# A change to a kernel

A Trainium2 kernel in raw Bass. Each change is traced through the code before it is run; then its result is given, and at the end why.

## The inputs

From the reference program:

~~~python
D_MODEL = 1024
BATCH = 1
SEQ = 256
DEPTH = 2
N_A_LAYERS = DEPTH // 2
N_B_LAYERS = DEPTH - N_A_LAYERS
QB = 128
DA_HEAD_DIM = 64
DA_HEADS = D_MODEL // (2 * DA_HEAD_DIM)
DA_QK = DA_HEADS * 2 * DA_HEAD_DIM
DA_V = DA_HEADS * 2 * DA_HEAD_DIM
DA_IN = 2 * DA_QK + DA_V + DA_V
LAMBDA_INIT = tuple(0.8 - 0.6 * math.exp(-0.3 * l) for l in range(N_A_LAYERS))
SB_HEAD_DIM = 64
SB_HEADS = D_MODEL // SB_HEAD_DIM
SB_W = SB_HEADS * SB_HEAD_DIM
SB_IN = SB_W + SB_W
ROPE_THETA = 500000.0
ROT_DIM = DA_HEAD_DIM // 4
RMS_EPS = 1e-6
N_AB_LAYERS = (DEPTH + 1) // 2
N_C_LAYERS = DEPTH // 2
M_HEADS = 4
M_QK_DIM = 64
M_V_DIM = 128
M_CHUNK = 64
GATE_SOFTCAP = 15.0
G_HEADS = 4
G_K_DIM = 128
G_V_DIM = 128
G_CHUNK = 64
SHORT_CONV = 4
C_HEADS = 8
C_K_DIM = D_MODEL // C_HEADS
C_V_DIM = D_MODEL // C_HEADS
C_CHUNK = 32
D_FF = 2816
FFN_CONV = 3
EPS = 1e-6
M_QK = M_HEADS * M_QK_DIM
M_V = M_HEADS * M_V_DIM
G_QK = G_HEADS * G_K_DIM
G_V = G_HEADS * G_V_DIM
def setup_inputs(seed=0):
    out = dict(first_inputs(seed))
    for name, value in second_inputs(seed + 1).items():
        if name != "x":
            out[name + "_2"] = value
    return out
def setup_inputs(seed=0):
    import zlib
    import numpy as np
    out = dict(_drawn_inputs(seed))
    spreads = {}
    factors = {'a_q_norm': 3.567,
     'a_k_norm': 3.083,
     'a_lk2': 8.0,
     'a_subln': 2.781,
     'kv_norm': 4.094,
     'b_norm': 3.904,
     'norm_gains_2': 3.275,
     'ab_m_norm_2': 8.0,
     'ab_g_a_log_2': 8.0,
     'ab_g_dt_bias_2': 3.098,
     'ab_g_norm_2': 8.0,
     'c_lb_logits_2': 8.0,
     'c_norm_2': 8.0,
     'ffn_conv_b_2': 8.0}
    for name, (base, spread) in spreads.items():
        noise = np.random.default_rng([zlib.crc32(name.encode()), seed]).standard_normal(out[name].shape)
        drawn = base * np.exp(spread * noise) if base else spread * noise
        out[name] = __import__('jax').numpy.asarray(drawn.astype(out[name].dtype))
    for name, factor in factors.items():
        out[name] = (out[name] * factor).astype(out[name].dtype)
    return out
~~~

## The kernel

This version passes the check below. Parts that the changes do not touch are left out, as marked.

~~~python
import itertools
import math
import numpy as np
import concourse.bass as bass
from concourse import mybir
F32 = mybir.dt.float32
F32R = mybir.dt.float32r
I32 = mybir.dt.int32
ALU = mybir.AluOpType
ACT = mybir.ActivationFunctionType
AX = mybir.AxisListType
P = 128
D = 1024
S = 256
ST = S // P
KT = D // P
NC = 512
# ... lines 18 to 26 left out
NEG = -1.0e30
NEAR, FAR = 32, 5
HB = 64
PK = 2
PIECE = PK * NC
RAW, SPLIT, AHEAD = 6, 3, 2
SCR = 13312
# ... lines 34 to 42 left out
    assert at <= P
    ROW["conv_g"] = P
    for l in range(2):
        for i, name in enumerate(("tap0", "tap1", "tap2", "bias")):
            ROW[f"{name}_{l}"] = (2 + 2 * l + i // 2) * P + (i % 2) * 2 * FT
_rows()
CONST = {}
def _const():
    at = 0
    for name, n in [("causal_neg", P), ("cos", ST * ROT // 2), ("sin", ST * ROT // 2), ("upper", P),
                    ("after", P), ("sb_neg", P), ("neg_ones", P), ("ones", P), ("sb_mask", 3 * P), ("sb_bias", 3 * P),
                    ("levels", HB * (len(LEVELS) - 1)), ("ident64", HB), ("select", 4 * P), ("near", 16 * FAR), ("near_ident", NEAR)]:
        CONST[name] = (at, n)
        at += n
    return at
N_CONST = _const()
FIRST_CONST = CONST["upper"][0]
N_FIRST = P + KT
def constant_table():
    t = np.zeros((P, N_CONST), np.float32)
    r, c = np.arange(P)[:, None], np.arange(P)[None, :]
    def put(name, value):
        at, n = CONST[name]
        t[:, at:at + n] = value
    put("upper", r <= c)
    put("after", r > c)
    put("sb_neg", -(r >= c).astype(np.float32))
    put("neg_ones", -1.0)
    put("ones", 1.0)
    put("causal_neg", np.where(c <= r, 0.0, NEG))
    strict = (r < c).astype(np.float32)
    full = np.ones((P, P), np.float32)
    put("sb_mask", np.concatenate([strict, full, strict], 1))
    put("sb_bias", np.where(np.concatenate([strict, full, strict], 1) > 0, 0.0, NEG))
    rb, cb = r % HB, np.arange(HB)[None, :]
    put("levels", np.concatenate([(rb // (2 * n) == cb // (2 * n)) & (rb // n % 2 == 0) & (cb // n % 2 == 1)
                                  for n in LEVELS[:-1]], 1))
    put("ident64", rb == cb)
    half = ROT // 2
    inv = np.power(np.float32(ROPE_THETA), -np.arange(half, dtype=np.float32) / np.float32(half))
    ang = np.arange(S, dtype=np.float32)[:, None] * inv.astype(np.float32)[None, :]
    for name, f in (("cos", np.cos), ("sin", np.sin)):
        put(name, f(ang).astype(np.float32).reshape(ST, P, half).transpose(1, 0, 2).reshape(P, -1))
    sel = np.zeros((P, 4, P), np.float32)
    for h in range(4):
        sel[h, h] = 1.0
    put("select", sel.reshape(P, -1))
    near, c = np.arange(P)[:, None] % NEAR, np.arange(16)[None, :]
    put("near", np.concatenate([(near // (2 * n) == c // n) & (near // n % 2 == 0) for n in LEVELS[:FAR]], 1))
    put("near_ident", near == np.arange(NEAR)[None, :])
# ... lines 93 to 102 left out
HIDDEN = FFN_LAG + 2
def small_parameters(a):
    cols, par = np.zeros((P, 6 * P), np.float32), np.zeros((P, N_PAR), np.float32)
    def put(name, value):
        v = value.reshape(-1, P)
        cols[:, ROW[name]:ROW[name] + v.shape[0]] = v.T
    put("a_norm", a["a_norm"][0])
    put("kv_norm", a["kv_norm"])
    put("b_norm", a["b_norm"][0])
    put("subln", a["a_subln"][0])
    for l in range(2):
        put(f"n{l}0", a["norm_gains_2"][l, 0])
        put(f"n{l}2", a["norm_gains_2"][l, 2])
    put("m_norm", a["ab_m_norm_2"][0])
    put("g_norm", a["ab_g_norm_2"][0])
    put("c_norm", a["c_norm_2"][0])
    put("lb", a["c_lb_logits_2"])
    put("conv_m", a["ab_conv_m_2"][0])
    put("conv_g", a["ab_conv_g_2"][0])
    for l in range(2):
        for tap in range(3):
            put(f"tap{tap}_{l}", a["ffn_conv_w_2"][l, tap])
        put(f"bias_{l}", a["ffn_conv_b_2"][l])
# ... lines 126 to 128 left out
    for i, name in enumerate(("a_q_norm", "a_k_norm")):
        across("qk_gain", i * DA_DIM, a[name][0])
        par[:, PAR["qk_col"][0] + i] = np.tile(a[name][0], 2)
# ... lines 132 to 137 left out
    gates = np.concatenate([wab[:, AB_MG:AB_MG + 8], wab[:, AB_GAB:AB_GAB + 8]], 1)
    return cols, par, np.ascontiguousarray(gates.reshape(KT, P, 16).transpose(1, 0, 2).reshape(P, -1))
A_OUT = [(0, 0), (0, 1), (1, 0), (1, 1), (0, 2), (0, 3), (1, 2), (1, 3)]
A_FIRST = [(0, 0), (1, 0), (0, 1), (1, 1), (0, 2), (0, 3), (1, 2), (1, 3)]
def weight_pieces(a):
# ... lines 143 to 152 left out
    def up(l, j):
        w = a["ffn_w_up_2"][l].reshape(KT, P, 2, D_FF)[:, :, :, j * P:(j + 1) * P]
        for k in (0, KT // 2):
            pieces.append(w[k:k + KT // 2].transpose(1, 2, 0, 3))
# ... lines 157 to 182 left out
    return np.stack([p.reshape(P, PIECE) for p in pieces])
# ... lines 184 to 188 left out
class Engine:
    def __init__(self, nc, queue, name):
        self.queue, self.done, self.value = queue, nc.alloc_semaphore(f"{name}_done"), {}
        self.begin(Silent())
    def begin(self, q):
        self.q, self.count, self.met, self.turn = q, 0, {}, 0
    def mark(self, *step):
        self.count += 1
        if step:
            self.value[step] = self.count
        return 1
# ... lines 200 to 206 left out
def build(nc, a, out):
# ... lines 208 to 226 left out
    def over_big(name, at, *shape):
        return nc.alloc_sbuf_tensor_at(name, [P, *shape], F32R, offset=big_at + 4 * at)
    u_t = (sb("u_hi", KT, S, dt=F32R), over_scr("u_lo", SCR - 2048, KT, S))
    u2_t = (sb("u2_hi", KT, S, dt=F32R), over_scr("u2_lo", SCR - 4096, KT, S))
    y_t = (u2_t[0], u_t[1])
# ... lines 232 to 239 left out
    gate_w = sb("gate_w", KT, 16)
    psum = nc.alloc_psum_tensor("psum", [P, 8, NC], F32)
    def c_(name, lo=0, hi=None):
        at, n = CONST[name]
        return const[:, at + lo:at + (n if hi is None else hi)]
# ... lines 245 to 258 left out
    def tiny(*dims):
        n = int(np.prod(dims))
# ... lines 261 to 273 left out
    in_x = [nc.alloc_semaphore(f"in_x{kk}") for kk in range(KT // 2)]
# ... lines 275 to 279 left out
    def act_hi():
# ... lines 281 to 287 left out
        act.q.activation(w_hi[i % SPLIT][:, :], raw[i % RAW][:, :], ACT.Copy).then_inc(act.done, act.mark("hi", i))
    def dve_lo():
# ... lines 290 to 293 left out
        dve.wait_ge(act, "hi", i)
        dve.q.tensor_tensor(w_lo[i % SPLIT][:, :], raw[i % RAW][:, :], w_hi[i % SPLIT][:, :].bitcast(F32),
                            ALU.subtract).then_inc(dve.done, dve.mark("lo", i))
# ... lines 297 to 301 left out
    def mm(o, lhs, rhs, start=True, stop=True, loose=False):
        kw = {"skip_group_check": True} if loose else {}
        return pe.q.matmul(o, lhs, rhs, start=start, stop=stop, **kw)
    def mm3(o, lhs, rhs, start, stop):
        (lh, ll), (rh, rl) = lhs, rhs
        mm(o, lh, rh, start, False, True)
        mm(o, lh, rl, False, False, True)
        return mm(o, ll, rh, False, stop, True)
    def tr(o, src, n=P):
        return pe.q.transpose(o, src, ident[0:n, 0:n])
# ... lines 312 to 320 left out
    def pe_quarter(name, c, i, kind, src_t, u, pair, free=(), free1=(), first=False, between=None):
        banks = [2 * pair, 2 * pair + 1]
        n, s = pe_take()
        hi, lo = (view(w[s], 0, PK, NC) for w in (w_hi, w_lo))
# ... lines 325 to 329 left out
        for b in range(2):
# ... lines 331 to 335 left out
            for kk in range(PK):
                k = i * PK + kk
                if kind == "tokens":
                    last = mm3(psum[:, banks[b], :], [v[:, k, b * P:(b + 1) * P] for v in src_t],
                               (hi[:, kk, :], lo[:, kk, :]), k == 0, k == KT - 1)
                else:
                    if first:
                        pe.wait_ge(dve, u, "lo", i, kk)
                    for f in (2 * b, 2 * b + 1):
                        fs = slice(f * P, (f + 1) * P)
                        last = mm3(psum[:, banks[b], (f % 2) * S:(f % 2 + 1) * S], (hi[:, kk, fs], lo[:, kk, fs]),
                                   [v[:, k, :] for v in src_t], k == 0 and f % 2 == 0, k == KT - 1)
            if b == 1:
                last.then_inc(pe.done, pe.mark("used", n))
            elif i == KT // PK - 1:
                last.then_inc(pe.done, pe.mark("half0", name, c))
        if i == KT // PK - 1:
# ... lines 353 to 356 left out
    def token_products(n, i, t, src_t, bank):
        hi, lo = (view(w[n % SPLIT], 0, PK, NC) for w in (w_hi, w_lo))
        for kk in range(PK):
            k = i * PK + kk
            last = mm3(psum[:, bank, :], [v[:, k, t * P:(t + 1) * P] for v in src_t], (hi[:, kk, :], lo[:, kk, :]),
                       k == 0, k == KT - 1)
# ... lines 363 to 373 left out
    def act_token_half(name, c, dst, pair, norm=None):
# ... lines 375 to 379 left out
        act.q.activation(dst[:, 0], psum[:, 2 * pair, :], ACT.Copy, scale=scale).then_inc(
# ... lines 381 to 389 left out
    def act_feature_half(name, c, dst, pair, scale=1.0):
        act.wait_ge(pe, "half0", name, c)
        act.q.activation(dst[:, 0:2, :], psum[:, 2 * pair, :].rearrange("p (f t) -> p f t", f=2), ACT.Copy,
# ... lines 393 to 426 left out
    def pe_rms_row(name, bank, *free):
        pe.wait_ge(dve, "rms_diag", name)
        for step in free:
            pe.wait_ge(*step)
        for t in range(ST):
            last = mm(psum[:, bank, t * P:(t + 1) * P], c_("ones"), rms_diag[:, t, :])
        last.then_inc(pe.done, pe.mark("rms_row", name))
    def dve_rms_row(name, bank):
        dve.wait_ge(pe, "rms_row", name)
        dve.q.tensor_copy(rms_row, psum[:, bank, 0:S]).then_inc(dve.done, dve.mark("rms_row", name))
    def dve_feature_rms(name, c, dst, pair, scale, norm):
        dve.wait_ge(dve, "rms_row", norm)
        for b in range(2):
            dve.wait_ge(pe, f"half{b}", name, c)
            dve.q.scalar_tensor_tensor(dst[:, 2 * b:2 * b + 2, :],
                                       psum[:, 2 * pair + b, :].rearrange("p (f t) -> p f t", f=2), scale,
                                       rms_row.unsqueeze(1).broadcast_to([P, 2, S]), ALU.mult, ALU.mult).then_inc(
                dve.done, dve.mark(EV[b], name, c))
    def pe_feature(name, src, kk, ready, bank=None):
        b = 4 + kk if bank is None else bank
        for step in ready:
            pe.wait_ge(*step)
        for j in range(2):
            for t in range(ST):
                last = tr(psum[:, b, (j * ST + t) * P:(j * ST + t + 1) * P],
# ... lines 452 to 455 left out
    def act_first_features(name, dst, gain):
        act.wait_ge(pe, "turned", name, 0)
        for k in range(2):
            act.q.activation(dst[0][:, k, :], x_turned(k), ACT.Copy, scale=gain(k)).then_inc(
                act.done, act.mark("hi", name, 0, k))
    def dve_first_features(name, dst, gain):
        for k in range(2):
            dve.wait_ge(act, "hi", name, 0, k)
            dve.q.scalar_tensor_tensor(dst[1][:, k, :], x_turned(k), gain(k), dst[0][:, k, :].bitcast(F32), ALU.mult,
                                       ALU.subtract).then_inc(dve.done, dve.mark(name, "lo", 0, k))
        dve.also(name, "lo", 0)
    def act_feature(name, kk, dsts, turned=None, bank=None):
        b = 4 + kk if bank is None else bank
        act.wait_ge(pe, "turned", turned or name, kk)
        for (hi, lo), gain in dsts:
            for j in range(2):
                last = act.q.activation(hi[:, 2 * kk + j, :], psum[:, b, j * S:(j + 1) * S], ACT.Copy,
                                        scale=gain(2 * kk + j) if gain else 1.0)
        last.then_inc(act.done, act.mark("hi", name, kk))
    def dve_feature(name, kk, dsts, bank=None):
        b = 4 + kk if bank is None else bank
        dve.wait_ge(act, "hi", name, kk)
        for (hi, lo), gain in dsts:
            for j in range(2):
                k, x = 2 * kk + j, psum[:, b, j * S:(j + 1) * S]
                if gain:
                    last = dve.q.scalar_tensor_tensor(lo[:, k, :], x, gain(k), hi[:, k, :].bitcast(F32), ALU.mult,
                                                      ALU.subtract)
                else:
                    last = dve.q.tensor_tensor(lo[:, k, :], x, hi[:, k, :].bitcast(F32), ALU.subtract)
        last.then_inc(dve.done, dve.mark(name, "lo", kk))
    def pe_features(name, src, ready, free):
        for kk in range(KT // 2):
            pe_feature(name, src, kk, ready(kk) + free(kk))
    def act_features(name, dsts):
        for kk in range(KT // 2):
            act_feature(name, kk, dsts)
    def dve_features(name, dsts):
        for kk in range(KT // 2):
# ... lines 495 to 501 left out
        for step in ready:
# ... lines 503 to 507 left out
    def dve_head_norm(name, dst, o, gates, heads, sq, ready):
        sums, rstd = head_sums[name], head_rstd[name]
        for step in ready:
# ... lines 511 to 517 left out
        for t in range(ST):
            dve.wait_ge(dve, "gated", name, t)
            dve.q.tensor_tensor(dst[:, t], dst[:, t], rstd[:, t, :].unsqueeze(2).broadcast_to([P, heads, P]),
# ... lines 521 to 530 left out
    def pool_post_gain(layer, which, *ready):
        for step in ready:
            pool.wait_ge(*step)
        gain = a["norm_gains_2"][layer, which, :].rearrange("(a n) -> a n", a=1).broadcast_to([P, D])
# ... lines 535 to 554 left out
    def pe_a_first():
        pe.turn += 1
        hi, lo = (view(w[0], 0, PK, NC) for w in (w_hi, w_lo))
# ... lines 558 to 568 left out
    def act_first_hi(half):
        act.q.wait_ge(arrived[0] if half else in_half, 16)
        cs = slice(half * NC, (half + 1) * NC)
        act.q.activation(w_hi[0][:, cs], raw[0][:, cs], ACT.Copy).then_inc(act.done, act.mark("first_hi", half))
        if half:
            act.also("hi", 0)
    def dve_first_lo(half):
        dve.wait_ge(act, "first_hi", half)
        cs = slice(half * NC, (half + 1) * NC)
        dve.q.tensor_tensor(w_lo[0][:, cs], raw[0][:, cs], w_hi[0][:, cs].bitcast(F32), ALU.subtract).then_inc(
# ... lines 579 to 596 left out
        for kk in range(KT // 2):
# ... lines 598 to 619 left out
        for kk in range(KT // 2):
# ... lines 621 to 625 left out
    def sp_program():
        sp_x(0)
        for i in range(n_pieces):
            if i >= RAW:
                sp.wait_ge(act, "hi", i - RAW)
# ... lines 631 to 645 left out
            elif i == 16:
                sp.q.dma_start(gate_w[:, :, :].rearrange("p k n -> p (k n)"), a["gate_w"]).then_inc(
# ... lines 648 to 726 left out
        for step in evicted("A", c):
# ... lines 728 to 737 left out
    def act_a_turned(c):
        act.wait_ge(pe, "A.turned", c)
        act.q.activation(a_feat(c)[:, :, 0:P], b4(A_TURN_BANK[c]), ACT.Copy, scale=qk_col[:, c % 2:c % 2 + 1]).then_inc(
# ... lines 741 to 749 left out
    def dve_a_rope(c):
        x = a_groups(c)
        if c % 2:
            dve.wait_ge(act, "rstd", "A.qk", c)
            dve.q.tensor_tensor(x, x, qk_rstd[:, c].unsqueeze(3).broadcast_to([P, ST, 8, DA_DIM]), ALU.mult).then_inc(
# ... lines 755 to 781 left out
    def pe_a_mixed(h):
# ... lines 783 to 790 left out
        for j in range(3):
            last = tr(bt[:, j * P:(j + 1) * P], mixed[h % 2][:, j * P:(j + 1) * P])
# ... lines 793 to 796 left out
        for step in evicted("A", 4 + h // 4):
# ... lines 798 to 806 left out
    def act_a_mixed(h):
# ... lines 808 to 810 left out
        act.q.activation(mixed_t[h % 2], bt[:, 0:3 * P], ACT.Copy).then_inc(act.done, act.mark("A.mixT", h))
# ... lines 812 to 849 left out
    def dve_a_out(h):
        dve.wait_ge(pe, "A.value", h)
        dve.q.tensor_tensor(ao_tok[:, :, h * P:(h + 1) * P], bo[:, 0:S].rearrange("p (t n) -> p t n", t=ST),
                            inv[:, h, :, 0].unsqueeze(2).broadcast_to([P, ST, P]), ALU.mult).then_inc(
# ... lines 854 to 874 left out
    def dve_a_pair_norm(e):
# ... lines 876 to 878 left out
        dve.q.tensor_tensor(y, y, ao_rstd[:, e].unsqueeze(3).broadcast_to([P, ST, 2, P]), ALU.mult).then_inc(
# ... lines 880 to 890 left out
    def pe_a():
        pe_a_first()
        for i in range(1, 4):
            pe_quarter("A", 0, i, "tokens", u_t, "na", 0, A_BEFORE[0], between=pe_a_turns if i == 1 else None)
        pe_chunk("A", 1, "tokens", u_t, "na", a_pair(1), A_BEFORE[1])
        for i in range(4):
            pe_quarter("A", 2, i, "tokens", u_t, "na", 0, *by_bank(A_BEFORE[2]))
# ... lines 898 to 901 left out
        for step in range(DA_HEADS + 2):
# ... lines 903 to 928 left out
        for kk in range(2):
            pe_nb_feature(kk)
        pe_a_out(7)
    def act_a():
# ... lines 933 to 939 left out
        act.q.activation(ident_r[:, :], ident, ACT.Copy)
        act.q.activation(causal_r[:, 0:P], c_("causal_neg"), ACT.Copy)
        act.q.activation(causal_r[:, P:2 * P], ident, ACT.Copy, scale=0.0)
        act.q.activation(causal_r[:, 2 * P:], c_("causal_neg"), ACT.Copy).then_inc(act.done, act.mark("A.causal"))
# ... lines 944 to 960 left out
        for step in range(DA_HEADS + 2):
# ... lines 962 to 1009 left out
        for kk in range(2):
            act_feature("nb", kk, NB)
    def dve_a_lambda():
        dve.wait_ge(act, "A.lam_e")
        dve.q.tensor_tensor(neg_lam, lam_e[:, 1:2], lam_e[:, 0:1], ALU.subtract).then_inc(
            dve.done, dve.mark("A.neg_lam"))
        dve.wait_ge(dve, "A.neg_lam")
        dve.q.tensor_scalar(neg_lam, neg_lam, LAMBDA_INIT, None, ALU.subtract).then_inc(dve.done, dve.mark("A.lam"))
    def dve_a_parameters():
# ... lines 1019 to 1022 left out
        for i, (name, half) in enumerate((("cos", 0), ("sin", 1), ("sin", 0), ("cos", 1))):
            last = dve.q.tensor_tensor(
                turns[:, :, i], c_(name).rearrange("p (t d) -> p t d", t=ST).unsqueeze(1).broadcast_to([P, 2, ST, 8]),
                qk_gain[:, :, 8 * half:8 * half + 8].unsqueeze(2).broadcast_to([P, 2, ST, 8]), ALU.mult)
# ... lines 1027 to 1057 left out
        for step in range(DA_HEADS + 2):
# ... lines 1059 to 1113 left out
    N00 = [(u_t, gain_of("n00"))]
    NB, NB2 = [(u_t, gain_of("kv_norm"))], [(u2_t, gain_of("b_norm"))]
# ... lines 1116 to 1118 left out
    bv_tok, b_gate = view(big, 0, ST, D), view(big, ST * D, KT, S)
    bo_t, by_t = view(big, 2 * ST * D, KT, S), normed[:, :, :].rearrange("p t (j s) -> p (t j) s", s=S)
# ... lines 1121 to 1125 left out
    sb_neg_r, neg_ones_r, sb_bias_r = (over_scr(n, at, P) for n, at in (("sb_neg_r", 8960), ("neg_ones_r", 9088),
                                                                         ("sb_bias_r", 6144)))
# ... lines 1128 to 1138 left out
    def pe_b_quarter(n):
        if n < 16:
            c = 4 + n // 4
            pe_quarter("B", c, n % 4, "tokens" if c < 6 else "features", u_t if c < 6 else u2_t, "nb" if c < 6 else "nb2", 0,
# ... lines 1143 to 1158 left out
    def pe_b_scores(hp):
# ... lines 1160 to 1162 left out
        pe.wait_ge(act, "B.neg")
# ... lines 1164 to 1168 left out
        for c in range(2):
            last = mm(zz[:, c, :].rearrange("p (j n) -> p j n", n=P)[:, 0:3:2, :], ident_r[:, :],
                      sb_bias_r[:, :].unsqueeze(1).broadcast_to([P, 2, P]), False, True, True)
# ... lines 1172 to 1181 left out
    def pe_b_value(hp):
        i, bank = hp % 2, 2 + hp % 2
        pe.wait_ge(act, "B.stick", hp)
        for step in evicted("B", 4) + evicted("B", 5):
# ... lines 1186 to 1189 left out
        for c, r, vh in heads:
            mm(psum[r, bank, 0:S], bv_tok[:, 0, vh], stick[i][:, c, 0:S], True, False, True)
        for c, r, vh in heads:
            last = mm(psum[r, bank, P:S], bv_tok[:, 1, vh], stick[i][:, c, S:384], False, True, True)
# ... lines 1194 to 1197 left out
    def act_yb(kk):
        act.wait_ge(dve, "B.gated", YB_PART[kk])
        act.wait_ge(pe, "B.quarter", 12 + kk)
        act.q.activation(u2_t[0][:, yb_tiles(kk), :], by_t[:, yb_tiles(kk), :], ACT.Copy).then_inc(
            act.done, act.mark("hi", "yb", kk))
    def dve_yb(kk):
        dve.wait_ge(act, "hi", "yb", kk)
        dve.q.tensor_tensor(u2_t[1][:, yb_tiles(kk), :], by_t[:, yb_tiles(kk), :],
                            u2_t[0][:, yb_tiles(kk), :].bitcast(F32), ALU.subtract).then_inc(
# ... lines 1207 to 1211 left out
            act.wait_ge(dve, "B.plus", hp - 2)
        act.q.activation(work[i], zz, ACT.Abs).then_inc(act.done, act.mark("B.abs", hp))
        act.wait_ge(act, "B.abs", hp)
        act.q.activation(work[i], work[i], ACT.Exp, scale=-1.0).then_inc(act.done, act.mark("B.exp", hp))
        act.wait_ge(act, "B.exp", hp)
        act.q.activation(work[i], work[i], ACT.Ln, bias=1.0).then_inc(act.done, act.mark("B.ln", hp))
    def act_b_neg():
        act.q.wait_ge(in_const, 16)
        act.q.activation(sb_neg_r[:, :], c_("sb_neg"), ACT.Copy)
        act.q.activation(neg_ones_r[:, :], c_("neg_ones"), ACT.Copy)
        act.q.activation(sb_bias_r[:, :], c_("sb_bias", 0, P), ACT.Copy).then_inc(act.done, act.mark("B.neg"))
    def act_b_stick(hp):
        act.wait_ge(pe, "B.sum", hp)
        if hp >= 2:
            act.wait_ge(pe, "B.value", hp - 2)
        act.q.activation(stick[hp % 2], sb_z[hp % 2], ACT.Exp).then_inc(act.done, act.mark("B.stick", hp))
    def act_b_gate():
        act.wait_ge(dve, "ev", "B", 6)
        act.q.preload_act_table_set("silu_and_others")
        act.q.activation(b_gates(6), b_gates(6), ACT.Silu).then_inc(act.done, act.mark("B.gate", 0))
        act.q.preload_act_table_set("natural_log_exp_and_others")
# ... lines 1233 to 1247 left out
    def dve_b_soft(hp):
# ... lines 1249 to 1254 left out
        dve.q.tensor_tensor(soft_lo[i][:, :, :], soft[i], soft_hi[i][:, :, :].bitcast(F32), ALU.subtract).then_inc(
# ... lines 1256 to 1272 left out
    def dve_lower_bounds():
# ... lines 1274 to 1276 left out
        dve.q.tensor_tensor(lbe, lg, lbm.unsqueeze(1).broadcast_to([P, 2, 8]), ALU.subtract).then_inc(
# ... lines 1278 to 1283 left out
        dve.q.tensor_tensor(lbe, lbe, lbs.unsqueeze(1).broadcast_to([P, 2, 8]), ALU.mult).then_inc(
# ... lines 1285 to 1288 left out
        dve.q.tensor_tensor(lb, lb, lbe[:, 0, :], ALU.subtract).then_inc(dve.done, dve.mark("C.lb5"))
# ... lines 1290 to 1295 left out
    def pe_b():
        pe.q.wait_ge(in_const, 16)
        for c in range(4):
# ... lines 1299 to 1301 left out
            for i in range(4):
                pe_quarter("B", c, i, "features", u_t if c < 2 else u2_t, "nb" if c < 2 else "nb2", c % 2, *before)
# ... lines 1304 to 1308 left out
        for step in b_evicted(1) + b_evicted(3) + [(dve, "nb2", "lo", 3)]:
            pe.wait_ge(*step)
        for step in range(2):
# ... lines 1312 to 1314 left out
        for step in range(2, HP + 1):
# ... lines 1316 to 1354 left out
        for step in range(2, HP + 1):
# ... lines 1356 to 1373 left out
        for kk in range(2):
# ... lines 1375 to 1400 left out
        for step in range(2, HP + 1):
# ... lines 1402 to 1424 left out
        dve_add("Bo", 0)
        dve_lo()
        dve_feature("n00", 0, N00)
        dve_feature("n00", 1, N00)
        dve_lo()
        dve_add("Bo", 1)
    cv = feat
    v1 = view(big, 0, ST, M_HEADS, P + 1)
    o_gate = view(big, 1032, ST, NC)
    g_gate = view(big, 2056, ST, NC)
    gate_hi, gate_lo = over_big("gate_hi", 3080, KT, 16), over_big("gate_lo", 3208, KT, 16)
    g_row = view(big, 3336, S)
    hm, m_sq = view(big, 3080, ST, 4, P), view(big, 4104, ST, 4, P)
    c_row, b_row = view(big, 5128, S), view(big, 5384, S)
    raw_cv = [view(big, 5896 + i * 1024, 4, S) for i in range(2)]
    dm = view(big, 5896, M_HEADS, 384)
    sq_qk = [normed[:, i, :].rearrange("p (f s) -> p f s", s=S) for i in range(2)]
    taps_out = sq_qk
    ym = normed
    gu, gu_f = view(scr, 0, 4, ST, P), view(scr, 0, 2, NC)
    kd, state = view(scr, 0, 4, P), view(scr, 512, 4, P)
# ... lines 1446 to 1463 left out
    id4 = ident.unsqueeze(1).broadcast_to([P, 4, P])
# ... lines 1465 to 1471 left out
    def level_mask(i):
        return c_("levels", i * HB, (i + 1) * HB)
    def row_bcast(rows_of, h, dst):
        return mm(dst, c_("select", h * P, (h + 1) * P)[0:4, :], rows_of[0:4, :])
    def tok_heads(v):
        return v.rearrange("p (t h) -> p t h", t=ST)
    def over_heads(v):
        return v.unsqueeze(2).broadcast_to([P, 4, P])
    def ab_evicted(c):
        return [(dve, "ev", "AB", c)] if c < 4 else [(act, "ev", "AB", c)] if c > 4 else evicted("AB", c)
    AB_FREE = {0: [[(dve, "Bo", "x0", 0)], [(dve, "Bo", "x0", 1)]], 1: [[(dve, "Bo", "x", 0)], [(dve, "Bo", "x", 1)]]}
    def pe_ab_quarter(c, i):
        free = AB_FREE.get(c) or by_bank(ab_evicted(5 if c == 6 else c - 2))
        pe_quarter("AB", c, i, "features" if c < 4 else "tokens", u_t, "n00", AB_PAIR[c], *free)
    def act_gate_w():
        act.q.wait_ge(in_gate_w, 16)
        act.wait_ge(dve, "B.gated", 2)
        act.q.activation(gate_hi[:, :, :], gate_w[:, :, :], ACT.Copy).then_inc(act.done, act.mark("AB.gate_w"))
    def dve_gate_w():
        dve.wait_ge(act, "AB.gate_w")
        dve.q.tensor_tensor(gate_lo[:, :, :], gate_w[:, :, :], gate_hi[:, :, :].bitcast(F32), ALU.subtract).then_inc(
            dve.done, dve.mark("AB.gate_w"))
    def pe_gate_rows():
        pe.wait_ge(dve, "AB.gate_w")
        for k in range(KT):
            if k % 2 == 0:
                pe.wait_ge(dve, "n00", "lo", k // 2)
            last = mm3(psum[0:16, 4, 0:S], (gate_hi[:, k, :], gate_lo[:, k, :]), [v[:, k, :] for v in u_t], k == 0,
                       k == KT - 1)
        last.then_inc(pe.done, pe.mark("AB.gate_rows"))
    def dve_gate_rows():
        dve.wait_ge(pe, "AB.gate_rows")
        dve.q.tensor_copy(g_row[0:16, :], psum[0:16, 4, 0:S]).then_inc(dve.done, dve.mark("AB.g_row"))
    def pe_gate_tokens():
        pe.wait_ge(dve, "AB.g_row")
        for t in range(ST):
            last = tr(psum[:, 5, t * 16:(t + 1) * 16], g_row[0:16, t * P:(t + 1) * P], 16)
        last.then_inc(pe.done, pe.mark("AB.g_tok"))
    def dve_gate_tokens():
        dve.wait_ge(pe, "AB.g_tok")
        dve.q.wait_ge(in_gain, 32)
        for t in range(ST):
            dve.wait_ge(act, "rstd", "n00", t)
            last = dve.q.scalar_tensor_tensor(g_tok[:, t, :], psum[:, 5, t * 16:(t + 1) * 16], norm_rstd["n00"][t],
                                              gate_bias, ALU.mult, ALU.add)
        last.then_inc(dve.done, dve.mark("AB.g_tok"))
    def act_gates():
# ... lines 1519 to 1532 left out
    def dve_gates():
# ... lines 1534 to 1561 left out
        dve.q.scalar_tensor_tensor(gate, a_log1, -1.0, ea.unsqueeze(1).broadcast_to([P, ST, 4]), ALU.mult,
                                   ALU.mult).then_inc(dve.done, dve.mark("AB.gate"))
    def pe_u():
        pe.wait_ge(act, "AB.f_ln")
        pe.wait_ge(dve, "AB.g_row")
        mm(psum[:, 4, 0:4], c_("upper"), f_soft[:, 0, :])
        mm(psum[:, 4, 4:8], c_("ones"), f_soft[:, 0, :], True, False)
        mm(psum[:, 4, 4:8], c_("upper"), f_soft[:, 1, :], False, True).then_inc(pe.done, pe.mark("AB.u"))
# ... lines 1570 to 1576 left out
    def pe_a_rows():
        pe.wait_ge(dve, "AB.a_tok")
        for t in range(ST):
            last = tr(psum[0:4, 5, t * P:(t + 1) * P], a_tok[:, t, :])
        last.then_inc(pe.done, pe.mark("AB.a_rows"))
    def dve_c_row():
        dve.wait_ge(pe, "AB.a_rows")
        dve.q.tensor_tensor_scan(c_row[0:4, :], c_("ones")[0:4, 0:1].broadcast_to([4, S]), psum[0:4, 5, 0:S], 0.0,
                                 ALU.mult, ALU.max).then_inc(dve.done, dve.mark("AB.c_row"))
    def pe_c_tokens():
        pe.wait_ge(dve, "AB.c_row")
        for t in range(ST):
            last = tr(psum[:, 4, t * 4:t * 4 + 4], c_row[0:4, t * P:(t + 1) * P], 4)
        last.then_inc(pe.done, pe.mark("AB.c_tok"))
    def dve_enm():
        dve.wait_ge(pe, "AB.c_tok")
        dve.q.tensor_tensor(enm, u_tok, tok_heads(psum[:, 4, 0:8]), ALU.subtract).then_inc(dve.done, dve.mark("AB.enm"))
# ... lines 1594 to 1602 left out
    def act_tap3(c):
        tiles, taps, stride, base = CONV[c]
        act.wait_ge(dve, "ev", "AB", c)
        for f in range(4):
            act.q.activation(cv[:, tiles + f, :], raw_cv[c % 2][:, f, :], ACT.Copy,
# ... lines 1608 to 1622 left out
    def act_v_product(n):
# ... lines 1624 to 1629 left out
        for f in range(4):
            last = act.q.activation(taps_out[n % 2][:, f, :], raw_cv[0][:, f, :], ACT.Copy,
# ... lines 1632 to 1653 left out
    def pe_ss(c, bank, free):
        pe.wait_ge(act, "AB.sq", c)
        pe.wait_ge(*free)
        for t in range(ST):
            for h in range(4):
                last = mm(psum[:, bank, 8 + t * 4 + h:9 + t * 4 + h], sq_qk[c][:, h, t * P:(t + 1) * P], c_("ones", 0, 1))
        last.then_inc(pe.done, pe.mark("AB.ss", c))
    def pe_gsum():
        pe.wait_ge(pool, "AB.gu")
        pe.wait_ge(dve, "rms_row", "n00")
        for i in range(2):
            last = mm(psum[:, 6 + i, :], c_("after"), gu_f[:, i, :])
        last.then_inc(pe.done, pe.mark("AB.gsum"))
    def pe_eg():
        pe.wait_ge(dve, "AB.gate")
        mm(psum[:, 5, 0:4], c_("upper"), gate[:, 1, :]).then_inc(pe.done, pe.mark("AB.eg"))
# ... lines 1670 to 1672 left out
    def act_rk():
# ... lines 1674 to 1677 left out
        act.q.activation(ln_rk, ln_rk, ACT.Copy, scale=-0.5).then_inc(act.done, act.mark("AB.ln_rk"))
# ... lines 1679 to 1696 left out
    def pe_b_rows():
        pe.wait_ge(dve, "AB.b_rk")
        pe.wait_ge(dve, "AB.enm")
        for t in range(ST):
            last = tr(psum[0:4, 4, t * P:(t + 1) * P], b_rk[:, t, :])
# ... lines 1702 to 1741 left out
    def pe_k_t():
        pe.wait_ge(dve, "AB.at", 1)
        for h in range(4):
            last = tr(psum[:, 5, h * P:(h + 1) * P], gk[:, h, 0:P])
# ... lines 1746 to 1777 left out
    def dve_level0():
        id64 = c_("ident64").unsqueeze(1).broadcast_to([P, 4, HB])
# ... lines 1780 to 1807 left out
    def act_yy(i):
        g = slice(0, P) if i < LAST else halves[1]
        for q in range(2):
            act.wait_ge(pe, "AB.cx", i, q)
            act.q.activation(quad(yy, q)[g], h4(4 + q)[g], ACT.Copy).then_inc(act.done, act.mark("AB.yy", i, q))
# ... lines 1813 to 1836 left out
    def dve_xx(i):
        for q in range(2):
# ... lines 1839 to 1841 left out
            dve.q.tensor_tensor(dst, dst, change, ALU.subtract).then_inc(dve.done, dve.mark("AB.xx", i, q))
    def act_xt():
        for q in range(2):
            act.wait_ge(dve, "AB.xx", LAST - 1, q)
        for g in halves:
            last = act.q.activation(xt.rearrange("p (q j) n -> p q j n", q=2)[g, :, :, g], xb[g, :, 1], ACT.Copy)
# ... lines 1848 to 1856 left out
    def pool_cm(i):
# ... lines 1858 to 1865 left out
        pool.q.tensor_tensor(cm[i % 2], at_near, level_mask(i).unsqueeze(1).broadcast_to([P, 8, HB]), ALU.mult).then_inc(
            pool.done, pool.mark("AB.cm", i))
    def pe_cb():
        for step in ab_evicted(4):
# ... lines 1870 to 1873 left out
    def dve_dm():
# ... lines 1875 to 1880 left out
        for h in range(M_HEADS):
            cb = psum[:, h // 2, (h % 2) * S:(h % 2 + 1) * S]
            dve.q.tensor_scalar(dm[:, h, 0:S], cb, a_tok[:, 0, h:h + 1], 0.0, ALU.subtract, ALU.max)
            last = dve.q.tensor_scalar(dm[:, h, S:384], cb[:, P:S], a_tok[:, 1, h:h + 1], 0.0, ALU.subtract, ALU.max)
# ... lines 1885 to 1888 left out
    def dve_dm_causal():
        diag = dm.rearrange("p h (j n) -> p h j n", n=P)[:, :, 0:3:2, :]
        dve.wait_ge(act, "AB.dm")
        dve.q.tensor_tensor(diag, diag, c_("upper").unsqueeze(1).unsqueeze(1).broadcast_to([P, 4, 2, P]),
# ... lines 1893 to 1915 left out
    def dve_m_out(e):
# ... lines 1917 to 1930 left out
        for t in range(ST):
            last = dve.q.tensor_tensor(hm[:, t, hs], o[:, t, :, 0:P],
                                       den[:, t, hs].unsqueeze(2).broadcast_to([P, 2, P]), ALU.mult)
# ... lines 1934 to 1949 left out
    def dve_m_heads():
# ... lines 1951 to 1953 left out
        dve.q.tensor_tensor(y, y, head_rstd["M"].unsqueeze(3).broadcast_to([P, ST, 4, P]), ALU.mult).then_inc(
# ... lines 1955 to 2017 left out
    def act_n(t):
        act.wait_ge(pe, "AB.n", t)
        act.wait_ge(pe, "AB.cx", LAST, 1)
        act.q.activation(v_new[:, t], b4(6), ACT.Copy).then_inc(act.done, act.mark("AB.n", t))
# ... lines 2022 to 2031 left out
    def act_state():
        act.wait_ge(pe, "AB.state")
        act.q.activation(state, b4(7), ACT.Copy).then_inc(act.done, act.mark("AB.state"))
    def act_o0():
        act.wait_ge(pe, "AB.o", 0)
        act.q.activation(o_raw[:, 0], b4(4), ACT.Copy).then_inc(act.done, act.mark("AB.o", 0))
# ... lines 2038 to 2042 left out
    def dve_ks():
# ... lines 2044 to 2049 left out
        dve.q.tensor_tensor(rhs[:, 1], rhs[:, 1], tmp, ALU.subtract).then_inc(dve.done, dve.mark("AB.rhs1"))
# ... lines 2051 to 2080 left out
        for kk in range(2, 4):
# ... lines 2082 to 2159 left out
    def act_ab():
# ... lines 2161 to 2169 left out
        for t in range(ST):
            last = act.q.activation(half_rstd[:, t:t + 1], norm_rstd["n00"][t], ACT.Copy, scale=0.5)
# ... lines 2172 to 2215 left out
        act.q.activation(v1[:, 0, :, 0:P], b4(0), ACT.Copy, scale=norm_rstd["n00"][0]).then_inc(
# ... lines 2217 to 2366 left out
    def pool_ab():
# ... lines 2368 to 2372 left out
        pool.q.tensor_tensor(gu, c_("upper").unsqueeze(1).unsqueeze(1).broadcast_to([P, 4, ST, P]),
                             gate.rearrange("p t h -> p h t").unsqueeze(3).broadcast_to([P, 4, ST, P]),
# ... lines 2375 to 2388 left out
        pool.q.tensor_tensor(attn, attn, c_("upper").unsqueeze(1).broadcast_to([P, 8, P]), ALU.mult).then_inc(
# ... lines 2390 to 2457 left out
    def pe_x_turn(norm, t, kk):
        for j in range(2):
            k = 2 * kk + j
            last = tr(x_turned(k)[:, t * P:(t + 1) * P], x_res[:, t, k * P:(k + 1) * P])
        if t == ST - 1:
            last.then_inc(pe.done, pe.mark("turned", norm, kk))
    def pe_n2_features(l, name, free):
        for kk in range(KT // 2):
# ... lines 2466 to 2472 left out
        for kk in range(3):
# ... lines 2474 to 2477 left out
    u_both = over_scr("u_both", SCR - 4096, KT, 2, S)
    u_f = (u_both[:, :, 0, :], u_both[:, :, 1, :])
# ... lines 2480 to 2482 left out
    up_sum = [view(scr, 2048 + HIDDEN * 512 + i * 512, 2, S) for i in range(2)]
    ffn_out = psum[:, 4:8, :].rearrange("p (t b) n -> p t (b n)", t=ST)
    ffn_gained = view(scr, 0, ST, D)
    def pe_up(l, j, name):
        for part in range(2):
            n, s = pe_take()
            hi, lo = (view(w[s], 0, 2, KT // 2, P) for w in (w_hi, w_lo))
            if j >= 2:
                pe.wait_ge(dve, "up_read", l, j - 2)
            for group in ((0, 1, 2, 3),) if j else ((0, 1), (2, 3)):
                for pair in sorted({kk // 2 for kk in group}):
                    if part + pair:
                        pe.wait_ge(dve, f"n{l}2", "lo", 2 * part + pair)
                if j == 0 and part == 0 and group[0] == 2:
                    pe_n2_last(l, name, 3)
                for i in range(2):
                    for kk in group:
                        if part + kk // 2 == 0:
                            pe.wait_ge(dve, f"n{l}2", "lo", 0, kk)
                        k, bank = part * KT // 2 + kk, 2 * (j % 2) + i
                        mm(psum[:, bank, :], hi[:, i, kk, :], u_both[:, k, :, :].rearrange("p a s -> p (a s)"), k == 0,
                           False, True)
                for i in range(2):
                    for kk in group:
                        k, bank = part * KT // 2 + kk, 2 * (j % 2) + i
                        last = mm(psum[:, bank, 0:S], lo[:, i, kk, :], u_f[0][:, k, :], False, k == KT - 1, True)
            last.then_inc(pe.done, pe.mark("used", n))
        pe.also("up", l, j)
    def act_up(l, j):
        bank = 2 * (j % 2)
        act.wait_ge(pe, "up", l, j)
        if j >= 2:
            act.wait_ge(dve, "conv", l, j - 2)
        act.q.activation(up_sum[j % 2], psum[:, bank:bank + 2, 0:S], ACT.Copy).then_inc(act.done, act.mark("up", l, j))
    def dve_up_sum(l, j):
        bank = 2 * (j % 2)
        dve.wait_ge(act, "up", l, j)
        dve.q.tensor_tensor(up_sum[j % 2], psum[:, bank:bank + 2, S:2 * S], up_sum[j % 2], ALU.add).then_inc(
            dve.done, dve.mark("up_read", l, j))
        dve.wait_ge(dve, "rms_row", f"n{l}2")
        dve.wait_ge(dve, "up_read", l, j)
        dve.q.tensor_tensor(up_sum[j % 2], up_sum[j % 2], rms_row.unsqueeze(1).broadcast_to([P, 2, S]),
                            ALU.mult).then_inc(dve.done, dve.mark("up_sum", l, j))
    def act_taps(l, j):
        act.wait_ge(dve, "up_sum", l, j)
        if j >= 2:
            act.wait_ge(dve, "prod", l, j - 2)
        for i in range(2):
            last = act.q.activation(conv[j % 2][:, i, :], up_sum[j % 2][:, i, :], ACT.Identity,
                                    scale=col(f"tap2_{l}", j + i * FT), bias=col(f"bias_{l}", j + i * FT))
        last.then_inc(act.done, act.mark("tap2", l, j))
    def dve_taps(l, j):
        dve.wait_ge(act, "tap2", l, j)
        for i, tap in ((0, 1), (1, 1), (0, 0), (1, 0)) if j < FT - 1 else ((0, 1), (0, 0), (1, 1), (1, 0)):
# ... lines 2537 to 2539 left out
            dve.q.scalar_tensor_tensor(conv[j % 2][:, i, back:], up_sum[j % 2][:, i, 0:S - back],
# ... lines 2541 to 2555 left out
    def act_hid(l, j):
# ... lines 2557 to 2559 left out
        act.q.activation(hid[j % HIDDEN][0][:, :], prod[j % 2], ACT.Copy).then_inc(act.done, act.mark("hid", l, j))
    def dve_hid(l, j):
        dve.wait_ge(act, "hid", l, j)
        dve.q.tensor_tensor(hid[j % HIDDEN][1][:, :], prod[j % 2], hid[j % HIDDEN][0][:, :].bitcast(F32),
                            ALU.subtract).then_inc(dve.done, dve.mark("hid", l, j))
    def down_tile(n, j, t, c):
        s = n % SPLIT
        return mm3(psum[:, 4 + 2 * t + c, :], [v[:, t * P:(t + 1) * P] for v in hid[j % HIDDEN]],
# ... lines 2568 to 2607 left out
        for kk in range(1, 4):
# ... lines 2609 to 2636 left out
        for kk in range(1, 4):
# ... lines 2638 to 2720 left out
    N10 = [(u_t, gain_of("n10"))]
# ... lines 2722 to 2746 left out
        for kk in (2, 3):
# ... lines 2748 to 2752 left out
    def pe_c_quarter(n):
        c = n // 4
        free = [[(dve, "up_read", 0, FT - 2), (dve, "up_read", 0, FT - 1)]] if c < 2 else by_bank(c_evicted(c - 2))
        pe_quarter("C", c, n % 4, "features" if c < 4 else "tokens", u_t, "n10", c % 2, *free,
# ... lines 2757 to 2789 left out
    def dve_c_q(g):
        hs = heads_of(g)
        dve.wait_ge(act, "C.silu", g)
        dve.q.tensor_tensor(cq[:, hs, :], cq[:, hs, :], q_scale[:, hs].unsqueeze(2).broadcast_to([P, 4, S]),
# ... lines 2794 to 2811 left out
    def c_whole(n, g, half):
        blocks = whole[n].rearrange("p (g b two) -> p g b two", g=2, two=2)[:, g, :, half]
        return blocks.unsqueeze(2).broadcast_to([P, GB // (2 * n), n])
# ... lines 2815 to 2828 left out
    def dve_c_diag(g):
        dve.wait_ge(pe, "C.diag", g)
        dve.q.tensor_tensor(group_near(g), psum[:, c_bank(1, g), 0:8 * NEAR].rearrange("p (j n) -> p j n", n=NEAR),
                            c_("near_ident").unsqueeze(1).broadcast_to([P, 8, NEAR]), ALU.mult).then_inc(
# ... lines 2833 to 2886 left out
    def dve_c_kept(i, g):
# ... lines 2888 to 2894 left out
        mask = c_("near", 16 * i, 16 * (i + 1)).rearrange("p (b n) -> p b n", n=n)
        src = psum[:, c_bank(i, g), 0:128].rearrange("p (j b n) -> p j b n", j=8, n=n)
        dve.q.copy_predicated(dst, mask.bitcast(I32).unsqueeze(1).broadcast_to([P, 8, 16 // n, n]), src).then_inc(
            dve.done, dve.mark("C.kept", i, g))
    def act_c_near(g):
        act.wait_ge(dve, "C.kept", FAR - 1, g)
        act.wait_ge(pool, "C.att0")
        for lo in range(0, P, NEAR):
            block = slice(lo, lo + NEAR)
            last = act.q.activation(group_att(g)[block, :, block], group_near(g)[block], ACT.Copy)
        last.then_inc(act.done, act.mark("C.near", g))
    def act_c_kept(i, g):
# ... lines 2907 to 2910 left out
        for b in range(P // (2 * n)):
            rows_in_block = slice(2 * n * b, 2 * n * b + n)
            last = act.q.activation(group_att(g)[rows_in_block, :, 2 * n * b + n:2 * n * (b + 1)],
                                    src[rows_in_block, :, b, :], ACT.Copy)
        last.then_inc(act.done, act.mark("C.kept", i, g))
    def act_c_att1(g):
        act.wait_ge(pe, "C.level", len(LEVELS), g)
        act.q.activation(att1[:, heads_of(g), :], b4(c_bank(len(LEVELS), g)), ACT.Copy).then_inc(
# ... lines 2919 to 2922 left out
        for step in c_evicted(4 + g):
# ... lines 2924 to 2967 left out
        for kk in range(2):
# ... lines 2969 to 3004 left out
        for kk in range(1, 4):
# ... lines 3006 to 3062 left out
        for kk in range(1, 4):
# ... lines 3064 to 3168 left out
def kernel(**inputs):
# ... lines 3170 to 3172 left out
    cols, par, gate_w = small_parameters(inputs)
# ... lines 3174 to 3183 left out
~~~

## The check

Each version is built for the chip and then run in the instruction-level simulator with its race detector on. The run must end, and the outputs must be finite and agree with the reference within bounds. A version can fail by a data race, a semaphore race, a deadlock, NaN or inf, wrong values, a read of memory that it has not written, or a refusal by the build. The simulator fills memory that was never written with NaN and refuses most reads of bytes that still belong to an earlier tile. The race detector takes semaphore waits and drains, with what follows from them, as order. Queue order serves between TensorE's matmuls and transposes, except in the row-tile case below; on another engine it does not order a compute instruction's write after an earlier compute instruction's read, whatever the distance. It also counts as data races, when nothing orders them, two engines on one PSUM bank and 32-partition quadrant, reads included; two matmuls from different row tiles of one tiling mode into one bank and quadrant; and two Pool instructions in which different Q7 cores both read or both write the same 16 partitions, the cores being counted from each operand's start partition. A wait on an engine's compute instruction covers its earlier compute instructions. Most reads of SBUF or PSUM bytes last written under another tensor's name are refused, padding included.

## Change 1, to the kernel above

~~~diff
--- before.py
+++ after.py
@@ -2500,7 +2500,11 @@
                         if part + kk // 2 == 0:
                             pe.wait_ge(dve, f"n{l}2", "lo", 0, kk)
                         k, bank = part * KT // 2 + kk, 2 * (j % 2) + i
-                        mm(psum[:, bank, :], hi[:, i, kk, :], u_both[:, k, :, :].rearrange("p a s -> p (a s)"), k == 0,
+                        if k == 0:
+                            for a in range(2):
+                                mm(psum[:, bank, 0:S], hi[:, i, kk, :], u_both[:, k, a, :], a == 0, False, True)
+                        else:
+                            mm(psum[:, bank, 0:S].unsqueeze(1).broadcast_to([P, 2, S]), hi[:, i, kk, :], u_both[:, k, :, :], False,
                            False, True)
                 for i in range(2):
                     for kk in group:
@@ -2517,7 +2521,7 @@
     def dve_up_sum(l, j):
         bank = 2 * (j % 2)
         dve.wait_ge(act, "up", l, j)
-        dve.q.tensor_tensor(up_sum[j % 2], psum[:, bank:bank + 2, S:2 * S], up_sum[j % 2], ALU.add).then_inc(
+        dve.q.tensor_copy(up_sum[j % 2], psum[:, bank:bank + 2, 0:S]).then_inc(
             dve.done, dve.mark("up_read", l, j))
         dve.wait_ge(dve, "rms_row", f"n{l}2")
         dve.wait_ge(dve, "up_read", l, j)
~~~

### Trace

1. Hunk by hunk.
 - `pe_up`, hi-weight pass: the single 512-column matmul into `psum[:, bank, :]` is replaced. For k == 0 there are two 256-column matmuls (a = 0, 1) into `psum[:, bank, 0:S]`. For k = 1..7 there is one matmul whose output is `psum[:, bank, 0:S].unsqueeze(1).broadcast_to([P, 2, S])` and whose moving operand is `u_both[:, k, :, :]`. Banks are 0 to 3, `2 * (j % 2) + i`.
 - `dve_up_sum`: the add of columns S:2S onto `up_sum[j % 2]` becomes a `tensor_copy` of columns 0:S. Its mark `up_read` is kept.

2. Arithmetic intended. Before, columns 0:256 held hi·u_hi plus lo·u_lo's sibling term lo·u_hi, and columns 256:512 held hi·u_lo; VectorE added the halves. Now all three terms must meet in columns 0:256. The lo pass, `mm(psum[:, bank, 0:S], lo[:, i, kk, :], u_f[0][:, k, :], False, k == KT - 1, True)`, already adds there and is unchanged. The sum has the same terms, added in another order, in fp32.

3. First trip, j = 0, part 0, group (0, 1), i = 0, bank 0. At kk = 0, k = 0: a = 0 has start True, clears the bits of bank 0 over four quadrants and writes columns 0:256. Then a = 1 has start False, finds the bits set and adds hi·u_lo. Bank 1 follows the same way for i = 1. Does a second start occur in a bank? The start argument is `a == 0` only under k == 0, and False elsewhere, so each bank gets one per j. For j ≥ 2 the bank is reused after `pe.wait_ge(dve, "up_read", l, j - 2)`.

4. Middle trip, k = 1. The output pattern has dims [128 partitions], [step 0, count 2], [step 1, count 256]: 512 output columns within one bank, which is the limit. The moving operand is [P, 2, 256], 512 columns, matching. Column n of u_hi and column n of u_lo both land on element n. Is the second landing an add or an overwrite? The Trainium skill's PSUM page states that a matmul without `first_mm` adds where the bit is set, element by element; all 256 bits were set by k = 0. On that rule both landings add, 256 columns apart. Splitting k = 0 keeps the repeated output away from the overwriting flag, where the second landing would have replaced the first.

5. Is a repeated output element forbidden? The warning against naming a destination element more than once concerns DMAs. For a matmul output with step 0 the Trainium skill does not say. An implementation that read all 512 destinations before writing would keep only hi·u_lo for k = 1..7 and give grossly wrong values. No printed line shows that; it remains the main exposure.

6. Last trip, j = 21, part 1, k = 4..7: bank 2 or 3, every hi matmul start False, then lo matmuls, the last with stop at k = 7. `last.then_inc(pe.done, pe.mark("used", n))` still hangs on a lo matmul, so the one increment per part is unchanged, and `pe.also("up", l, j)` names the later part. The two k = 0 matmuls carry no increment, so no counts shift.

7. Waits before reads of `u_both`. The k = 0 branch stands after `pe.wait_ge(dve, f"n{l}2", "lo", 0, kk)`, so both a = 0 and a = 1 are produced. For k ≥ 2 the `part + pair` waits stand as before.

8. VectorE copy. `tensor_copy(up_sum[j % 2], psum[:, bank:bank + 2, 0:S])`: shapes [P, 2, 256] on both sides, fp32, one PSUM input, legal. Does it race with `act_up`, which reads the same banks and writes the same `up_sum`? `dve.wait_ge(act, "up", l, j)` waits for ScalarE to finish, ordering both the bank and the overwrite. ScalarE's copy is merely redundant. TensorE's completion is inherited through ScalarE's wait on `up`.

9. Later readers. The following multiply waits on `up_read`, then reads `up_sum`, fully written by the copy. Columns S:2S of banks 0 to 3 are no longer written here, and the printed reader of them is gone. Space is unchanged.

10. Weighing. No wait or semaphore is altered, and start flags are sound. The riskiest access is the step-0 matmul output for k = 1..7; the element-by-element accumulation rule, with bits set at k = 0, closes it. If it fails, wrong values is the likeliest form, with a refused operand behind it. The forecast is a narrow pass.

Verdict before the run: it passes the check (chance of passing: 54 in 100).

### Result

The version was refused by the build.

~~~text
AssertionError: Matmult output 0 (psum): the access pattern [[4096, 128], [0, 2], [1, 256]] ([step, count] pairs, steps in elements) names some elements more than once. No semaphore wait can go between two writes of one instruction, and bass does not define which of them stays (an accumulating DMA loses additions). Name each element once, or split the instruction into several, each waiting for the one before to complete.
  line 3136, in pe_program: pe_ffn(0, "ab", features_read("yab"))
  line 2603, in pe_ffn: pe_up(l, j, name)
  line 2507, in pe_up: mm(psum[:, bank, 0:S].unsqueeze(1).broadcast_to([P, 2, S]), hi[:, i, kk, :], u_both[:, k, :, :], False,
  line 304, in mm: return pe.q.matmul(o, lhs, rhs, start=start, stop=stop, **kw)
~~~

## Trying a fix

The message refuses one matmul output, [[4096, 128], [0, 2], [1, 256]]. The 4096 is the 8 * 512 elements of a `psum` partition row, 128 the partitions, [0, 2] the `broadcast_to([P, 2, S])`, [1, 256] the columns `0:S`. That is the `else` arm in `pe_up`, reached first at k = 1, so each of 256 elements is named twice in one instruction. Step 5 raised the repeat but let it pass on accumulation; the builder forbids it whatever the start flag. The repair must give hi·u_hi and hi·u_lo separate instructions onto the same columns for every k. The k = 0 arm already has that form; it needs only to serve all k, with start True solely at k = 0, a = 0. TensorE queue order serves between the two. No other printed matmul output is broadcast.

~~~diff
--- before.py
+++ after.py
@@ -2501,10 +2501,6 @@
                             pe.wait_ge(dve, f"n{l}2", "lo", 0, kk)
                         k, bank = part * KT // 2 + kk, 2 * (j % 2) + i
-                        if k == 0:
-                            for a in range(2):
-                                mm(psum[:, bank, 0:S], hi[:, i, kk, :], u_both[:, k, a, :], a == 0, False, True)
-                        else:
-                            mm(psum[:, bank, 0:S].unsqueeze(1).broadcast_to([P, 2, S]), hi[:, i, kk, :], u_both[:, k, :, :], False,
-                           False, True)
+                        for a in range(2):
+                            mm(psum[:, bank, 0:S], hi[:, i, kk, :], u_both[:, k, a, :], k == 0 and a == 0, False, True)
                 for i in range(2):
                     for kk in group:
~~~

Every output in `pe_up` now names 256 distinct elements of one bank. Each bank gets one start per j, and the other matmuls add where its bits are set. The new matmuls carry no increment, so counts hold, and the waits still precede all reads of `u_both`. `dve_up_sum` copies the full sum after ScalarE's read. The remaining risk is a left-out use of columns S:2S or a shifted rounding; both look small. Chance of passing: 92 in 100.

The patched version passed the check.

The pass confirms that 256-column outputs for every `k`, with `dve_up_sum`'s `tensor_copy`, build and give values within bounds; the patched version was not run on a chip. It cures the fault and keeps the sum in PSUM, giving up only the single 512-column matmul for `k` above 0. `act_up`'s copy stays redundant. "let it pass on accumulation" belongs to step 10; step 5 left the access open.

## Why change 1 failed

The rule comes from the build's message: an output must name each element once, because no semaphore wait can go between two writes of one instruction and which of them stays is not defined. Before the change, one matmul into `psum[:, bank, :]` named 512 distinct columns, with hi·u_hi and hi·u_lo in separate halves, and VectorE added the halves afterwards.

On a chip. The build refuses this version, so no program exists and nothing reaches a chip.

The trace in hindsight. Step 5 stopped short. It asked exactly the right question, "Is a repeated output element forbidden?", noted a warning about DMAs, and left the access open as "the main exposure", but weighed it only as a risk of wrong values and not of a refusal. Step 10 then called the access closed by the element-by-element accumulation rule. That rule says what a matmul does on the bits and data that earlier matmuls left: it adds where the bit is set and overwrites where it is clear. Step 4 stretched it to two landings within one instruction, "256 columns apart", and rested on it.

The printed code showed the pattern before the run: `unsqueeze(1).broadcast_to([P, 2, S])` on an output gives a step of 0 with a count of 2. Step 10 also ranked wrong values ahead of a refused operand. A refusal needs no schedule and is met first, when the call is built.

Steps 3, 6, 7 and 8, on start flags, increments, waits and the VectorE copy, agree with the code, and the patched version, which keeps those lines or their form, passed.

To carry over. When a change puts `broadcast_to` or a step of 0 on an instruction's output, count the distinct elements against the elements named: by this message the build refuses a matmul output that names one twice. An accumulation rule stated between matmuls does not cover two writes within one.
